# A change to a kernel

A Trainium2 kernel in Tile. Each change is traced through the code before it is run; then its result is given, and at the end why.

## The inputs

From the reference program:

~~~python
D_MODEL = 1024
BATCH = 1
SEQ = 256
DEPTH = 2
DEC_BATCH = 8
DEC_SEQ = 8
PAST_LEN = 256
PAGE_SIZE = 128
D_MIX = D_MODEL
HEAD_DIM = 64
D_ATT = (3 * D_MIX) // 8
D_REC = (3 * D_MIX) // 8
D_CONV = D_MIX - D_ATT - D_REC
N_HEADS_ATT = D_ATT // HEAD_DIM
N_HEADS_REC = D_REC // HEAD_DIM
DILATED_BRANCHES = ((128, 1), (512, 4), (2048, 16))
WIN_MAX = max(w for w, _ in DILATED_BRANCHES)
ROPE_THETA = 10000.0
CONV_WIDTH = 3
D_FF = -(-8 * D_MODEL // (3 * 256)) * 256
D_IN_PROJ = 3 * D_ATT + 4 * D_REC + 3 * D_CONV
Q_BLOCK = 128
REC_CHUNK = 64
NORM_EPS = 1e-6
kernel_name = 'hymba_dilated_hgrn2_shortconv_step'
_drawn_inputs = setup_inputs
def setup_inputs(seed: int = 0) -> dict:
    key = jax.random.key(seed)
    ks = jax.random.split(key, 20)
    wbuf = min(WIN_MAX, PAST_LEN)
    f32 = jnp.float32
    nrm = lambda k, s: jax.random.normal(k, s, f32)
    return {
        'x_prompt': nrm(ks[0], (BATCH, SEQ, D_MODEL)),
        'x_sample': nrm(ks[1], (DEC_BATCH, DEC_SEQ, D_MODEL)),
        'cache_k': nrm(ks[2], (DEPTH, DEC_BATCH, wbuf, N_HEADS_ATT, HEAD_DIM)),
        'cache_v': nrm(ks[3], (DEPTH, DEC_BATCH, wbuf, N_HEADS_ATT, HEAD_DIM)),
        'state_hgrn': 0.5 * nrm(ks[4], (DEPTH, DEC_BATCH, N_HEADS_REC, HEAD_DIM, HEAD_DIM)),
        'state_conv': nrm(ks[5], (DEPTH, DEC_BATCH, CONV_WIDTH - 1, D_CONV)),
        'c_prompt': nrm(ks[6], (BATCH, D_MODEL)),
        'c_sample': nrm(ks[7], (DEC_BATCH, D_MODEL)),
        'w_ada': 0.5 * D_MODEL ** -0.5 * nrm(ks[8], (DEPTH, D_MODEL, 6 * D_MODEL)),
        'b_ada': 0.01 * nrm(ks[9], (DEPTH, 6 * D_MODEL)),
        'w_in': D_MODEL ** -0.5 * nrm(ks[10], (DEPTH, D_MODEL, D_IN_PROJ)),
        'conv_w': CONV_WIDTH ** -0.5 * nrm(ks[11], (DEPTH, CONV_WIDTH, D_CONV)),
        'conv_b': 0.01 * nrm(ks[12], (DEPTH, D_CONV)),
        'hgrn_lb_logits': 0.5 * nrm(ks[13], (DEPTH, D_REC)),
        'hgrn_norm_w': 1.0 + 0.01 * nrm(ks[14], (DEPTH, D_REC)),
        'w_out': D_MIX ** -0.5 * nrm(ks[15], (DEPTH, D_MIX, D_MODEL)),
        'w_ffn_in': D_MODEL ** -0.5 * nrm(ks[16], (DEPTH, D_MODEL, 2 * D_FF)),
        'w_ffn_out': D_FF ** -0.5 * nrm(ks[17], (DEPTH, D_FF, D_MODEL)),
        'final_norm_w': 1.0 + 0.01 * nrm(ks[18], (D_MODEL,)),
    }
def setup_inputs(seed=0):
    import zlib
    import numpy as np
    out = dict(_drawn_inputs(seed))
    spreads = {}
    factors = {}
    for name, (base, spread) in spreads.items():
        noise = np.random.default_rng([zlib.crc32(name.encode()), seed]).standard_normal(out[name].shape)
        drawn = base * np.exp(spread * noise) if base else spread * noise
        out[name] = jnp.asarray(drawn.astype(out[name].dtype))
    for name, factor in factors.items():
        out[name] = (out[name] * factor).astype(out[name].dtype)
    return out
~~~

## The kernel

This version passes the check below. Parts that the changes do not touch are left out, as marked.

~~~python
from contextlib import ExitStack
import numpy as np
import concourse.bass as bass
import concourse.tile as tile
from concourse import mybir
from concourse._compat import with_exitstack
FT = mybir.dt.float32
FR = mybir.dt.float32r
I32 = mybir.dt.int32
AF = mybir.ActivationFunctionType
OP = mybir.AluOpType
AX = mybir.AxisListType
DEPTH, DM, SEQ, NB, DS, PAST = 2, 1024, 256, 8, 8, 256
NS = NB * DS
T = SEQ + NS
KT = DM // 128
HD = 64
DA = 384
DC = 256
NP = 3
DFF = 2816
KF = DFF // 128
DIN = 3 * DA + 4 * DA + 3 * DC
EPS = 1e-6
LEVELS = 7
RING, WSP = 7, 4
SLOT = 1024
QA, KA, VA, QR, FRG, IR, GR, BC, CC, XC = 0, 3, 6, 9, 12, 15, 18, 21, 23, 25
WIN_TILES = [t + i for t, n in ((FRG, 3), (QR, 3), (IR, 3), (KA, 3), (QA, 3), (GR, 3), (VA, 3), (CC, 2), (XC, 2), (BC, 2))
             for i in range(n)]
WFO_PARTS = ((0, 6), (6, 5), (11, 6), (17, 5))
START = {0: 0, 1: 0, 2: 0, 3: 1, 4: 1, 5: 2}
FILL = (2, 6)
ADA_UNITS = [(0, 2), (0, 4), (0, 3), (0, 5), (1, 1), (1, 0), (1, 2), (1, 4), (1, 3), (1, 5)]
# ... lines 35 to 37 left out
    def ada(n):
        for _ in range(n):
            plan.append(next(units))
# ... lines 41 to 65 left out
def trunk(ctx, tc, A):
    nc = tc.nc
    PS = bass.MemoryType.PSUM
    pinned = set()
    class Engine:
        def __init__(self, name):
            self.name, self.engine = name, getattr(nc, name)
        def __getattr__(self, op):
            f = getattr(self.engine, op)
            def call(*args, **kw):
                r = f(*args, **kw)
                if self.name in pinned:
                    tc.keep_in_program_order(r)
                return r
            return call
    V, S, G, P, D = (Engine(n) for n in ("vector", "scalar", "gpsimd", "tensor", "sync"))
    consts = ctx.enter_context(tc.tile_pool(name="consts", bufs=1))
    ring = ctx.enter_context(tc.tile_pool(name="ring", bufs=RING))
    wsp = ctx.enter_context(tc.tile_pool(name="wsp", bufs=WSP))
    work = ctx.enter_context(tc.tile_pool(name="work", bufs=2))
    psum = ctx.enter_context(tc.tile_pool(name="psum", bufs=1, space=PS))
    def ps_mm():
        return psum.tile([128, 512], FT, name="mm", tag="mm", bufs=3)
    def ps_s(shape):
        return psum.tile(list(shape), FT, name="s", tag="s", bufs=2)
    def bank_s():
        return ps_s([128, 512])
    def ps_t(shape):
        return psum.tile(list(shape), FT, name="t", tag="t", bufs=2)
    def ps_a(shape):
        return psum.tile(list(shape), FT, name="a", tag="a", bufs=1)
    def tmp(n=T):
        t = work.tile([128, T], FT, name="tmp", tag="tmp", bufs=5)
        return t[:, :n]
    def slot(e):
        kind, l, i = e
        if kind == "wfo":
            k0, n = WFO_PARTS[i % 4]
            o = 128 * (i // 4 * KF + k0)
            return A["wfo"][l, 128 * o:128 * (o + 128 * n)].rearrange("(p n) -> p n", p=128), 128 * n
        return A[{"ada": "wada", "ada0": "wada0"}.get(kind, kind)][l, i], SLOT
# ... lines 107 to 109 left out
    mh = consts.tile([128, KT, T], FR, name="mh")
    ml = consts.tile([128, KT, T], FR, name="ml")
    spare = [("win", 0, 4), ("win", 0, 5)]
    def split():
# ... lines 114 to 121 left out
        else:
            hi = wsp.tile([128, SLOT], FR, name="whi")
            lo = wsp.tile([128, SLOT], FR, name="wlo")
# ... lines 125 to 128 left out
        def low():
            V.tensor_tensor(lo[:, :n], raw[:, :n], hi[:, :n], op=OP.subtract)
            state["freed"] += 1
        return low
    def pump():
        while True:
            did = False
            i = state["load"]
            if i < len(items) and (i - state["freed"] < RING or items[i] in early_raw):
# ... lines 138 to 141 left out
                else:
                    raws[i] = ring.tile([128, SLOT], FT, name="raw")
# ... lines 144 to 156 left out
    def next_kind():
        return items[state["take"]][0] if state["take"] < len(items) else None
    def take_raw():
        pump()
        i = state["take"]
        state["take"] += 1
        return items[i], raws.pop(i)
    def free_raw(e):
        if e != ("ada0", 1, 0):
            state["freed"] += 1
        pump()
    def take(kind):
        for end in run_ada():
            end()()
        pump()
        i = state["take"]
        assert items[i][0] == kind, (items[i], kind)
        state["take"] += 1
        return ready.pop(i)
    def free(n=1):
        state["out"] -= n
        pump()
    sides, rate = [], [3]
    def tick(n=1):
        for _ in range(n):
            while sides:
                try:
                    next(sides[0])
                    break
                except StopIteration:
                    sides.pop(0)
    def finish_sides():
        while sides:
            tick()
    cT = consts.tile([128, KT, 32], FT, name="cT")
    x = consts.tile([128, KT, T], FT, name="x")
    C = {}
    def split_cols(t, cols):
        c = 0
        for name, n in cols:
            C[name] = t[:, c:c + n]
            c += n
    early_cols = [("ident", 128), ("fold", 36), ("fold0", 18), ("bada", DEPTH * 48), ("logits", 2 * NP)]
    early = consts.tile([128, sum(n for _, n in early_cols)], FT, name="early")
# ... lines 201 to 204 left out
    sil = consts.tile([128, KT, 32], FT, name="sil")
    mod = [consts.tile([128, 48, 9], FT, name=f"mod{l}") for l in range(DEPTH)]
    ada_ps = {}
    def ada_step():
# ... lines 209 to 221 left out
        def copy():
            sb = tmp(256)
            S.activation(sb, ps, AF.Copy)
            return lambda: end(sb)
        def end(sb):
# ... lines 227 to 237 left out
            for l, t0, j0, j1, one in groups:
                n = 2 * (j1 - j0)
                bb = bada[:, l, t0:t0 + n, None].to_broadcast([128, n, 9])
                V.scalar_tensor_tensor(mod[l][:, t0:t0 + n, :], pt[:, 2 * j0:2 * j1], one, bb, op0=OP.add, op1=OP.add)
        return copy
    def run_ada(n=99):
        ends = []
        while n and next_kind() in ("ada", "ada0"):
            end = ada_step()
            if end:
                ends.append(end)
            n -= 1
        return ends
    ones = consts.tile([128, 128], FT, name="ones")
    V.memset(ones, 1.0)
    bones = consts.tile([128, 128], FT, name="bones")
# ... lines 254 to 256 left out
    eps = consts.tile([128, 1], FT, name="eps")
    V.memset(eps, EPS)
    junk = consts.tile([128, 1], FT, name="junk")
    def cut(hl, n):
        hi, lo = hl
        return [(hi[:, 128 * k:128 * k + 128], lo[:, 128 * k:128 * k + 128]) for k in range(n)]
    def mm3(out, w, xs, start, stop):
        (whi, wlo), (xhi, xlo) = w, xs
        P.matmul(out, whi, xhi, start=start, stop=False)
        P.matmul(out, whi, xlo, start=False, stop=False)
        P.matmul(out, wlo, xhi, start=False, stop=stop)
    def mtile(kind, xs, order=None, bank=None, last=False):
        pieces = cut(take(kind), KT)
        ps = (bank or ps_mm)()
        for i, k in enumerate(order or range(KT)):
            mm3(ps[:, :T], pieces[k], xs[k], i == 0, i == KT - 1)
            if i % rate[0] == rate[0] - 1:
                tick()
        if not last:
            free()
        return ps
    def take3(kind):
        return [cut(take(kind), KT) for _ in range(3)]
# ... lines 280 to 293 left out
    def start(rb):
        banks = [ps_mm, ps_mm, ps_mm, lambda: ps_s([128, 512]), lambda: ps_s([128, 512]), lambda: ps_t([128, 512])]
        group, new, fill = [], [], []
        for b in range(4):
# ... lines 298 to 345 left out
    def hilo(hi, lo, src):
        S.activation(hi, src, AF.Copy)
        V.tensor_tensor(lo, src, hi, op=OP.subtract)
    sums = {}
    def add_square(k):
        if k == 0:
            sums["acc"] = work.tile([128, T], FT, name="sqacc", bufs=1)
            S.activation(sums["acc"], x[:, 0], AF.Square)
        elif k < KT - 1:
            sq = tmp()
            S.activation(sq, x[:, k], AF.Square)
            G.tensor_tensor(sums["acc"], sums["acc"], sq, op=OP.add)
        else:
            table(AF.Abs_reciprocal_sqrt, x[:, KT - 2, 0:1])
            sums["last"] = tmp()
            S.activation(sums["last"], x[:, k], AF.Square)
    def inv_rms(y, ps, width):
        S.activation(y, ps, AF.Abs_reciprocal_sqrt, bias=eps, scale=1.0 / width)
        t = tmp()
        V.scalar_tensor_tensor(t, ps, EPS * width, y, op0=OP.add, op1=OP.mult)
        V.scalar_tensor_tensor(t, t, -0.5 / width, y, op0=OP.mult, op1=OP.mult)
        V.scalar_tensor_tensor(y, t, 1.5, y, op0=OP.add, op1=OP.mult)
    def table(func, dep):
        S.activation(junk, dep, func)
    def per_seq(l, t):
        return mod[l][:, t, 1:9, None].to_broadcast([128, NB, DS])
    def seqs(ap):
        return ap.rearrange("p (b t) -> p b t", b=NB)
    hh = consts.tile([128, KT, T], FR, name="hh")
    hl = consts.tile([128, KT, T], FR, name="hl")
    h = [(hh[:, k], hl[:, k]) for k in range(KT)]
    class Modulation:
        def __init__(self, l, rb, sh, sc):
            self.l, self.rb, self.sh, self.sc, self.ts = l, rb, sh, sc, {}
        def scaled(self, k):
            self.ts[k] = tmp(SEQ)
            V.scalar_tensor_tensor(self.ts[k], x[:, k, :SEQ], mod[self.l][:, self.sc + k, 0:1], self.rb[:, :SEQ],
                                   op0=OP.mult, op1=OP.mult)
        def high(self, k):
            S.activation(hh[:, k, :SEQ], self.ts[k], AF.Identity, bias=mod[self.l][:, self.sh + k, 0:1], scale=1.0)
        def low(self, k):
            V.scalar_tensor_tensor(hl[:, k, :SEQ], self.ts[k], mod[self.l][:, self.sh + k, 0:1], hh[:, k, :SEQ],
                                   op0=OP.add, op1=OP.subtract)
        def us_seq(self, E, src, part, k0, k1, op):
            E.tensor_tensor(us_all[:, k0:k1].rearrange("p k (b t) -> p k b t", b=NB),
                            src[:, k0:k1].rearrange("p k (b t) -> p k b t", b=NB),
                            mod[self.l][:, part + k0:part + k1, 1:9, None].to_broadcast([128, k1 - k0, NB, DS]), op=op)
        def us_scale(self, E, k0, k1, first=False):
            self.us_seq(E, x[:, :, SEQ:] if first else us_all, self.sc, k0, k1, OP.mult)
        def us_shift(self, E, k0, k1):
            self.us_seq(E, us_all, self.sh, k0, k1, OP.add)
        def us_norm(self, E, k0, k1, first=True):
            E.tensor_tensor(us_all[:, k0:k1], x[:, k0:k1, SEQ:] if first else us_all[:, k0:k1],
                            self.rb[:, None, SEQ:].to_broadcast([128, k1 - k0, NS]), op=OP.mult)
        def us_high(self, k0, k1):
            S.activation(hh[:, k0:k1, SEQ:], us_all[:, k0:k1], AF.Copy)
        def us_low(self, k0, k1):
            V.tensor_tensor(hl[:, k0:k1, SEQ:], us_all[:, k0:k1], hh[:, k0:k1, SEQ:], op=OP.subtract)
    us_all = consts.tile([128, KT, NS], FT, name="us_all")
    def norm(finish, l=None, sh=None, sc=None, kind=None):
# ... lines 406 to 415 left out
        m.rb = work.tile([128, T], FT, name="rstd", bufs=1)
        inv_rms(m.rb, ps, DM)
        if kind:
            ends += run_ada(FILL[1])
            pinned.remove("tensor")
            m.us_norm(V, 0, 2, first=False)
            m.scaled(0)
            m.high(0)
            m.us_shift(V, 0, 2)
            m.us_high(0, 2)
            m.scaled(1)
            m.low(0)
            m.us_low(0, 2)
            m.high(1)
            m.low(1)
            m.us_norm(G, 2, KT, first=False)
            m.us_shift(G, 2, KT)
            folds = [end() for end in ends]
        free()
        pinned.clear()
        if not kind:
            return m.rb
        def before(k):
            if k > 1:
                m.scaled(k)
                m.high(k)
                if k == 2:
                    m.us_high(2, KT)
                m.low(k)
                if k == 2:
                    m.us_low(2, KT)
            if k == 1:
                for done in folds:
                    done()
            if k == KT - 1:
                table(AF.Silu if kind == "wfi" else AF.Sigmoid, hl[:, k, 0:1].bitcast(FT))
        return group, before
    def residual(l, g, m, ps):
        t = work.tile([128, NS], FT, name="rt")
        V.tensor_tensor(seqs(t), seqs(ps[:, SEQ:T]), per_seq(l, g + m), op=OP.mult)
        V.scalar_tensor_tensor(x[:, m, :SEQ], ps[:, :SEQ], mod[l][:, g + m, 0:1], x[:, m, :SEQ],
                               op0=OP.mult, op1=OP.add)
        V.tensor_tensor(x[:, m, SEQ:], x[:, m, SEQ:], t, op=OP.add)
        add_square(m)
    def begin():
        D.dma_start(cT, A["cT"])
        for i in (0, 4):
            D.dma_start(x[:, i:i + 4], A["xT"][:, i:i + 4])
        D.dma_start(early, A["early"])
        pump()
        S.activation(sil, cT, AF.Silu)
        ps = ps_t([128, T])
        acc = work.tile([128, T], FT, name="sqacc", bufs=1)
        for k in range(KT):
            sq = tmp() if k else acc
            S.activation(sq, x[:, k], AF.Square)
            if 0 < k < KT - 1:
                V.tensor_tensor(acc, acc, sq, op=OP.add)
        P.matmul(ps, ones, acc, start=True, stop=False)
        P.matmul(ps, ones, sq, start=False, stop=True)
        rb = work.tile([128, T], FT, name="rstd", bufs=1)
        inv_rms(rb, ps, DM)
        return rb
    late_cols = [("cos", T), ("sin", T), ("Bp", 384), ("Bs", PAST + 32), ("bmask", NB), ("sel", 64),
                 ("convw", DEPTH * 8), ("normw", DEPTH * NP), ("fnw", KT)]
    late = consts.tile([128, sum(n for _, n in late_cols)], FT, name="late")
    masks = consts.tile([128, LEVELS, 64], I32, name="masks")
    split_cols(late, late_cols)
    cos, sin, Bp, Bs, bmask, fnw = (C[n] for n in ("cos", "sin", "Bp", "Bs", "bmask", "fnw"))
    sel = C["sel"].rearrange("p (h c) -> p h c", h=2)
    convw = C["convw"].rearrange("p (l j i) -> p l j i", l=DEPTH, j=2)
    normw = C["normw"].rearrange("p (l c) -> p l c", l=DEPTH)
    AT = consts.tile([128, 2, 2, NP, 128], FT, name="AT")
    G.memset(AT, 0.0)
    ATs = consts.tile([128, NP, 64], FT, name="ATs")
    G.memset(ATs, 0.0)
    Qbd = consts.tile([128, NP, NB, 32], FT, name="Qbd")
    G.memset(Qbd, 0.0)
    lb = consts.tile([128, DEPTH, NP], FT, name="lb")
    lbc = consts.tile([128, DEPTH, NP], FT, name="lbc")
    def lower_bounds():
        mx = consts.tile([128, NP], FT, name="lmx")
        sm = consts.tile([128, 2, NP], FT, name="lsm")
        V.tensor_tensor(mx, logits[:, 0], logits[:, 1], op=OP.max)
        V.tensor_tensor(sm, logits, mx[:, None, :].to_broadcast([128, 2, NP]), op=OP.subtract)
        S.activation(sm, sm, AF.Exp)
        V.tensor_tensor(mx, sm[:, 0], sm[:, 1], op=OP.add)
        V.reciprocal(mx, mx)
        V.tensor_tensor(sm, sm, mx[:, None, :].to_broadcast([128, 2, NP]), op=OP.mult)
        V.tensor_tensor(mx, sm[:, 0], sm[:, 1], op=OP.add)
        V.tensor_tensor(lb[:, 0], sm[:, 0], sm[:, 0], op=OP.subtract)
        V.tensor_tensor(lb[:, 1], mx, sm[:, 0], op=OP.subtract)
        V.tensor_scalar(lbc, lb, -1.0, 1.0, op0=OP.mult, op1=OP.add)
    def heads(hp):
        return slice(64 * hp, 64 * hp + 64)
    def block_diagonal(q):
        for p in range(NP):
            for hp in range(2):
                G.tensor_copy(Qbd[heads(hp), p, :, 8 * hp:8 * hp + 8], seqs(q[heads(hp), p, SEQ:]))
    def hgrn(l, mp, q, f, kk, iv, ivs, s0, o, active, done):
        def level(i, Qt, Kt, sample):
            E, O = ps_s([128, 2, NP, 64]), ps_s([128, 2, NP, 64])
            for cp in range(2):
                for p in range(NP):
                    for par in range(2):
                        c = 64 * (2 * cp + par)
                        for hp, d in enumerate((E, O)):
                            P.matmul(d[heads(par), cp, p, :], Kt[heads(hp), p, c:c + 64], Qt[heads(hp), p, c:c + 64],
                                     start=True, stop=True)
            d = None
            if sample:
                d = ps_t([128, NP, 64])
                for p in range(NP):
                    for hp in range(2):
                        P.matmul(d[heads(hp), p, :], Kt[heads(hp), p, SEQ:], Qt[heads(hp), p, SEQ:],
                                 start=True, stop=True)
            return E, O, d
        def keep(i, E, O, d):
            m = masks[:, i, None, None, :].to_broadcast([128, 2, NP, 64])
            V.copy_predicated(AT[:, :, 0, :, 0:64], m, E)
            V.copy_predicated(AT[:, :, 1, :, 0:64], m, O)
            if d is not None:
                V.copy_predicated(ATs, masks[:, i, None, :].to_broadcast([128, NP, 64]), d)
        Q = mp.tile([128, NP, T], FT, name="Q1", tag="Qr", bufs=2)
        V.tensor_tensor(Q, q, f, op=OP.mult)
# ... lines 541 to 543 left out
        K, F = kk, f
        L = 1
        for i in range(1, 9):
# ... lines 547 to 549 left out
            elif i == 7:
                E, O = ps_s([128, 2, NP, 64]), ps_s([128, 2, NP, 64])
                for cp in range(2):
                    for p in range(NP):
                        for hp, d in enumerate((E, O)):
                            c = 128 * cp
                            P.matmul(d[0:64, cp, p, :], K[heads(hp), p, c:c + 64], Q[heads(hp), p, c + 64:c + 128],
                                     start=True, stop=True)
            else:
                cross = mp.tile([128, 2, NP, 128], FT, name="cross", tag="f", bufs=1)
                E, O = ps_s([128, NP, 128]), ps_s([128, NP, 128])
                for p in range(NP):
                    for hp, d in enumerate((E, O)):
                        P.matmul(d[:, p, :], K[heads(hp), p, 0:128], Q[heads(hp), p, 128:256], start=True, stop=True)
            W = T if L <= 4 else SEQ
            n = W // (2 * L)
            def halves(t):
                return t[:, :, :W].rearrange("p c (n two l) -> p c n two l", two=2, l=L)
            Fh = F[:, :, :W // L].rearrange("p c (n two) -> p c n two", two=2)
            if i < 8:
                Qn = mp.tile([128, NP, W], FT, name=f"Q{2 * L}", tag="Qr", bufs=2)
                V.tensor_tensor(halves(Qn)[:, :, :, 1], halves(Q)[:, :, :, 1],
                                Fh[:, :, :, 0, None].to_broadcast([128, NP, n, L]), op=OP.mult)
                S.activation(halves(Qn)[:, :, :, 0], halves(Q)[:, :, :, 0], AF.Copy)
            Kn = mp.tile([128, NP, W], FT, name=f"K{2 * L}", tag="Kr", bufs=2)
            V.tensor_tensor(halves(Kn)[:, :, :, 0], halves(K)[:, :, :, 0],
                            Fh[:, :, :, 1, None].to_broadcast([128, NP, n, L]), op=OP.mult)
            S.activation(halves(Kn)[:, :, :, 1], halves(K)[:, :, :, 1], AF.Copy)
            if i < 8:
                Fn = mp.tile([128, NP, W // (2 * L)], FT, name=f"F{2 * L}", bufs=1)
                V.tensor_tensor(Fn, Fh[:, :, :, 0], Fh[:, :, :, 1], op=OP.mult)
                F = Fn
                Q = Qn
            K = Kn
# ... lines 584 to 595 left out
            if L == 8:
                K8, F8 = mp.tile([128, NP, NS], FT, name="K8", bufs=1), F
# ... lines 598 to 600 left out
        osq = mp.tile([128, NP, T], FT, name="osq", tag="Qr", bufs=2)
        def out(d, c, n):
            V.tensor_copy(o[:, :, c:c + n], d)
            S.activation(osq[:, :, c:c + n], d, AF.Square)
# ... lines 605 to 607 left out
        for u in range(2 * NP):
            for j in range(4):
                b = 4 * (u % 2) + j
                P.matmul(ps[32 * j:32 * j + 32, u, :], Qbd[:, u // 2, b, :], s0[:, u // 2, b, :], start=True, stop=True)
            if u % 2:
                yield
        so = mp.tile([128, 2 * NP, 64], FT, name="so", bufs=1)
        S.activation(so, ps, AF.Copy)
        yield
        d = ps_t([128, NP, NS])
        for p in range(NP):
            for hp in range(2):
                P.matmul(d[heads(hp), p, :], ivs[heads(hp), p, :], ATs[heads(hp), p, :], start=True, stop=False,
                         skip_group_check=True)
            for g in range(2):
                for hp in range(2):
                    P.matmul(d[heads(hp), p, 32 * g:32 * g + 32], so[:, 2 * p + g, :], sel[:, hp, :], start=False, stop=True,
                             skip_group_check=True)
        out(d, SEQ, NS)
        yield
        d = ps_t([128, NP, 128])
        for p in range(NP):
            for hp in range(2):
                c = 128 * p + 64 * hp
                P.matmul(d[heads(hp), p, :], iv[:, 0, c:c + 64], AT[:, 0, hp, p, :], start=True, stop=True)
        out(d, 0, 128)
        d = ps_t([128, NP, 128])
        for p in range(NP):
            for hp in range(2):
                c = 128 * p + 64 * hp
                P.matmul(d[heads(hp), p, :], iv[:, 1, c:c + 64], AT[:, 1, hp, p, :], start=True, stop=False)
            for hp in range(2):
                c = 128 * p + 64 * hp
                P.matmul(d[heads(hp), p, :], iv[:, 0, c:c + 64], cross[:, hp, p, :], start=False, stop=True)
        out(d, 128, 128)
        yield
        KTp = mp.tile([128, 2, NP, 128], FT, name="KTp", tag="Kr", bufs=2)
        for j in range(2):
            pt = ps_t([128, NP, 128])
            for p in range(NP):
                P.transpose(pt[:, p, :], K[:, p, 128 * j:128 * j + 128], ident)
            S.activation(KTp[:, j], pt, AF.Copy)
        pt = ps_t([64, NP, 128])
        for p in range(NP):
            P.transpose(pt[:, p, :], K8[:, p, :], ident)
        KTs = mp.tile([128, NP, 64], FT, name="KTs", bufs=1)
        for hp in range(2):
            S.activation(KTs[heads(hp)], pt[:, :, 64 * hp:64 * hp + 64], AF.Copy)
        yield
        pS = ps_s([128, NP, 128])
        for p in range(NP):
            for j in range(2):
                P.matmul(pS[:, p, :], KTp[:, j, p, :], iv[:, j, 128 * p:128 * p + 128], start=j == 0, stop=j == 1)
        hs = mp.tile([128, NP, 64], FT, name="hs", bufs=1)
        for hp in range(2):
            S.activation(hs[heads(hp)], pS[heads(hp), :, 64 * hp:64 * hp + 64], AF.Copy)
        D.dma_start(A["o_hp"][l], hs)
        yield
        for p in range(NP):
            ps = ps_t([128, T])
            P.matmul(ps, bones, osq[:, p], start=True, stop=True)
            inv_rms(osq[:, p], ps, HD)
            G.tensor_tensor(o[:, p], o[:, p], osq[:, p], op=OP.mult)
            yield
        for p in range(NP):
            Vx = mp.tile([128, NB, 64], FT, name="Vx", tag="F2", bufs=1)
            G.tensor_tensor(Vx, ivs[:, p, None, :].to_broadcast([128, NB, 64]),
                            bmask[:, :, None].to_broadcast([128, NB, 64]), op=OP.mult)
            G.tensor_tensor(s0[:, p], s0[:, p], F8[:, p, SEQ // 8:, None].to_broadcast([128, NB, 64]), op=OP.mult)
            yield
            pS = ps_s([128, NB, 64])
            for hp in range(2):
                P.matmul(pS[heads(hp)].rearrange("p b d -> p (b d)"), KTs[heads(hp), p, :],
                         Vx[heads(hp)].rearrange("p b d -> p (b d)"), start=True, stop=True)
            V.tensor_tensor(s0[:, p], s0[:, p], pS, op=OP.add)
            D.dma_start(A["o_hs"][l, :, p], s0[:, p])
        done()
    def rope(dst, ps):
        rot = tmp()
        for a, b, s in ((0, 32, -1.0), (32, 0, 1.0), (64, 96, -1.0), (96, 64, 1.0)):
            S.activation(rot[a:a + 32, :], ps[b:b + 32, :T], AF.Copy, scale=s)
        V.tensor_tensor(dst, ps[:, :T], cos, op=OP.mult)
        G.tensor_tensor(rot, rot, sin, op=OP.mult)
        V.tensor_tensor(dst, dst, rot, op=OP.add)
    def softmax(mp, sc, ps, bias, parts):
        n = parts[-1][1]
        V.scalar_tensor_tensor(sc[:, :n], ps[:, :n], HD ** -0.5, bias, op0=OP.mult, op1=OP.add)
        st = mp.tile([128, 3, 2], FT, name="smst", bufs=2)
        for i, (a, b) in enumerate(parts):
            V.tensor_reduce(st[:, 0, i:i + 1], sc[:, a:b], axis=AX.X, op=OP.max, negate=True)
        for i, (a, b) in enumerate(parts):
            S.activation(sc[:, a:b], sc[:, a:b], AF.Exp, bias=st[:, 0, i:i + 1], scale=1.0,
                         accum_out=st[:, 1, i:i + 1])
        m = len(parts)
        V.reciprocal(st[:, 2, :m], st[:, 1, :m])
        for i, (a, b) in enumerate(parts):
            G.tensor_scalar(sc[:, a:b], sc[:, a:b], st[:, 2, i:i + 1], None, op0=OP.mult)
    def attention(l, q, k, v, vs, mix, active):
        with tc.tile_pool(name=f"att{l}", bufs=2) as mp:
            units = [("p", 0, p) for p in range(NP)] + [("s", g, p) for g in range(2) for p in range(NP)]
            sc, PT, po, Kc, Vc = {}, {}, {}, {}, {}
            def caches(g):
                for c in (2 * g, 2 * g + 1):
                    Kc[c] = mp.tile([128, 2, NP, PAST], FT, name="Kc", bufs=2)
                    D.dma_start(Kc[c], A["ck"][l, c])
                    Vc[c] = mp.tile([128, 2, 2, DA], FT, name="Vc", bufs=2)
                    D.dma_start(Vc[c], A["cv"][l, c])
            def scores(i):
                kind, g, p = units[i]
                sc[i] = mp.tile([128, 2, 384], FT, name="sc")
                if kind == "p":
                    pss = []
                    for hp in range(2):
                        r = heads(hp)
                        ps = ps_s([128, 384])
                        P.matmul(ps[:, 0:128], q[r, p, 0:128], k[r, p, 0:128], start=True, stop=True)
                        P.matmul(ps[:, 128:384], q[r, p, 128:256], k[r, p, 0:256], start=True, stop=True)
                        pss.append(ps)
                    for hp in range(2):
                        softmax(mp, sc[i][:, hp], pss[hp], Bp, ((0, 128), (128, 384)))
                else:
                    ps = ps_s([128, PAST + 32])
                    for j in range(4):
                        P.matmul(ps[32 * j:32 * j + 32, 0:PAST], Qbd[:, p, 4 * g + j, :],
                                 Kc[2 * g + j // 2][:, j % 2, p, :], start=True, stop=True)
                    for j in range(4):
                        P.matmul(ps[32 * j:32 * j + 32, PAST:], Qbd[:, p, 4 * g + j, :],
                                 k[:, p, SEQ + 32 * g:SEQ + 32 * g + 32], start=True, stop=True)
                    softmax(mp, sc[i][:, 0], ps, Bs, ((0, PAST + 32),))
            def flip(i):
                kind, g, p = units[i]
                PT[i] = mp.tile([128, 2, 384], FT, name="PT")
                if kind == "p":
                    for hp in range(2):
                        pt = ps_t([128, 384])
                        for j in range(3):
                            P.transpose(pt[:, 128 * j:128 * j + 128], sc[i][:, hp, 128 * j:128 * j + 128], ident)
                        S.activation(PT[i][:, hp], pt, AF.Copy)
                else:
                    pt = ps_t([128, 384])
                    for j in range(2):
                        P.transpose(pt[:, 128 * j:128 * j + 128], sc[i][:, 0, 128 * j:128 * j + 128], ident)
                    P.transpose(pt[0:32, 256:384], sc[i][:, 0, PAST:PAST + 32], ident)
                    S.activation(PT[i][:, 0, 0:256], pt[:, 0:256], AF.Copy)
                    S.activation(PT[i][32 * g:32 * g + 32, 0, 256:384], pt[0:32, 256:384], AF.Copy)
            def values(i):
                kind, g, p = units[i]
                if kind == "p":
                    oa = ps_t([128, SEQ])
                    for hp in range(2):
                        c = 128 * p + 64 * hp
                        P.matmul(oa[heads(hp), 0:128], v[:, 0, c:c + 64], PT[i][:, hp, 0:128], start=True, stop=True)
                    for hp in range(2):
                        c = 128 * p + 64 * hp
                        P.matmul(oa[heads(hp), 128:256], v[:, 0, c:c + 64], PT[i][:, hp, 128:256], start=True, stop=False)
                    for hp in range(2):
                        c = 128 * p + 64 * hp
                        P.matmul(oa[heads(hp), 128:256], v[:, 1, c:c + 64], PT[i][:, hp, 256:384], start=False, stop=True)
                    hi, lo = mix[p]
                    hilo(hi[:, :SEQ], lo[:, :SEQ], oa)
                else:
                    pv = ps_t([128, 128])
                    r = slice(32 * g, 32 * g + 32)
                    P.matmul(pv, PT[i][r, 0, 256:384], vs[r, 128 * p:128 * p + 128], start=True, stop=False,
                             skip_group_check=True)
# ... lines 773 to 778 left out
                    po[i] = mp.tile([128, 128], FT, name="po")
                    S.activation(po[i], pv, AF.Copy)
            def place(i):
# ... lines 782 to 788 left out
                for hp in range(2):
                    r = heads(hp)
                    hilo(hi[r, c:c + 32].rearrange("p (j t) -> p j t", j=4),
                         lo[r, c:c + 32].rearrange("p (j t) -> p j t", j=4),
# ... lines 793 to 812 left out
    for l in range(DEPTH):
        with tc.tile_pool(name=f"mix{l}", bufs=1) as mp:
            up = mp.tile([128, 2, SEQ + 2], FT, name="up")
            us = mp.tile([128, 2, NB, DS + 2], FT, name="us")
            c0 = mp.tile([128, 2, NB, 2], FT, name="c0")
            mix = [(mh[:, k], ml[:, k]) for k in range(KT)]
            qR = mp.tile([128, NP, T], FT, name="qR")
            kR = mp.tile([128, NP, T], FT, name="kR")
            gs = mp.tile([128, NP, T], FT, name="gs")
            cc = mp.tile([128, 2, T], FT, name="cc")
            v = mp.tile([128, 2, DA], FT, name="v")
            vs = mp.tile([64, DA], FT, name="vs")
            o = mp.tile([128, NP, T], FT, name="o")
            hstack = ExitStack()
            hpool = hstack.enter_context(tc.tile_pool(name=f"hgrn{l}", bufs=1))
            s0 = hpool.tile([128, NP, NB, 64], FT, name="s0")
            q = hpool.tile([128, NP, T], FT, name="q", tag="Qr", bufs=2)
            f = hpool.tile([128, NP, T], FT, name="f", tag="f", bufs=1)
            kk = hpool.tile([128, NP, T], FT, name="kk", tag="Kr", bufs=2)
            iv = hpool.tile([128, 2, DA], FT, name="iv")
            ivs = hpool.tile([128, NP, 64], FT, name="ivs")
            def later(t, src, dst=None):
                first = t
                while len(first.shape) > 2:
                    first = first[:, 0]
                G.tensor_copy(first[:, 0:1], hl[:, KT - 1, 0:1].bitcast(FT))
                D.dma_start(t if dst is None else dst, src)
            def conv(j):
                w = convw[:, l, j]
                for dst, tap in ((cc[:, j, :SEQ], lambda i: up[:, j, i:i + SEQ]),
                                 (seqs(cc[:, j, SEQ:]), lambda i: us[:, j, :, i:i + DS])):
                    V.tensor_scalar(dst, tap(0), w[:, 0:1], w[:, 3:4], op0=OP.mult, op1=OP.add)
                    for i in (1, 2):
                        V.scalar_tensor_tensor(dst, tap(i), w[:, i:i + 1], dst, op0=OP.mult, op1=OP.add)
            def feature_out(t, ps):
                if FRG <= t < FRG + 3:
                    p = t - FRG
                    S.activation(f[:, p], ps[:, :T], AF.Sigmoid)
                    S.activation(kk[:, p], ps[:, :T], AF.Sigmoid, scale=-1.0)
                    V.tensor_scalar(f[:, p], f[:, p], lbc[:, l, p:p + 1], lb[:, l, p:p + 1], op0=OP.mult, op1=OP.add)
                    V.tensor_scalar(kk[:, p], kk[:, p], lbc[:, l, p:p + 1], None, op0=OP.mult)
                elif QR <= t < QR + 3:
# ... lines 855 to 879 left out
            def gate_rec():
                for p in range(NP):
                    V.scalar_tensor_tensor(o[:, p], o[:, p], normw[:, l, p:p + 1], gs[:, p], op0=OP.mult, op1=OP.mult)
                    hilo(*mix[3 + p], o[:, p])
            def token_major(p, ps, dst, samples):
                a = tmp()
                S.activation(a, ps[:, :T], AF.Copy)
                pt = ps_t([128, 3, 128])
                for j in range(2):
                    P.transpose(pt[:, j, :], a[:, 128 * j:128 * j + 128], ident)
                P.transpose(pt[0:NS, 2, :], a[:, SEQ:], ident)
                S.activation(dst[:, :, 128 * p:128 * p + 128], pt[:, 0:2], AF.Copy)
                samples(p, pt[0:NS, 2, :])
            def iv_samples(p, a):
                for hp in range(2):
                    S.activation(ivs[heads(hp), p, :], a[:, 64 * hp:64 * hp + 64], AF.Copy)
            def v_samples(p, a):
                S.activation(vs[:, 128 * p:128 * p + 128], a, AF.Copy)
            if l == 0:
                early_raw["ada0", 1, 0] = s0.rearrange("p a b c -> p (a b c)")[:, :SLOT]
                pinned.update(("vector", "scalar", "tensor", "sync"))
                first = start(begin())
                pinned.clear()
                later(late, A["late"])
                later(masks.bitcast(FT), A["masks"], masks)
                later(s0, A["s0"][0])
            else:
                first = mtiles(group, h, before=before)
                later(s0, A["s0"][l])
            later(c0, A["c0"][l])
            G.memset(up[:, :, 0:2], 0.0)
# ... lines 911 to 914 left out
            def hgrn_done():
                hstack.close()
                active.remove("hgrn")
                rate[0] = 2
            def add_hgrn():
                rate[0] = 3
                active.add("hgrn")
                sides.append(hgrn(l, hpool, q, f, kk, iv, ivs, s0, o, active, hgrn_done))
            if l == 0:
                add_hgrn()
            for t in WIN_TILES[len(first):]:
# ... lines 926 to 929 left out
                if t in (IR + 2, VA + 2):
                    active.add(t)
                if t == VA + 2:
                    D.dma_start(A["o_vp"][l], v)
# ... lines 934 to 936 left out
            D.dma_start(A["o_cp"][l], up[:, :, SEQ:])
            D.dma_start(A["o_cs"][l], us[:, :, :, DS:])
            order = [6, 7, 3, 4, 5, 0, 1, 2]
            for m, ps in enumerate(mtiles(take3("wout"), mix, order, before=lambda k: finish_sides() if k == 0 else None)):
# ... lines 941 to 945 left out
        with tc.tile_pool(name=f"ffn{l}", bufs=1) as fp:
            ah = fp.tile([128, KF, T], FR, name="ah")
            al = fp.tile([128, KF, T], FR, name="al")
            act = [(ah[:, k], al[:, k]) for k in range(KF)]
            ys = fp.tile([128, 3, T], FT, name="ys")
            def gated(k, pg, pu):
                a = tmp()
                S.activation(a, pg[:, :T], AF.Silu)
                V.tensor_tensor(a, a, pu[:, :T], op=OP.mult)
                hilo(*act[k], a)
            pend = mtiles(group, h, before=before)
            for k in range(KF):
                while len(pend) < 2:
                    pend.append(mtile("wfi", h, bank=bank_s if k == 1 else None))
                gated(k, pend.pop(0), pend.pop(0))
            for m in range(KT):
                ps = ps_mm()
                for part in range(4):
                    k0, n = WFO_PARTS[part]
                    pieces = cut(take("wfo"), n)
                    for k in range(n):
                        mm3(ps[:, :T], pieces[k], act[k0 + k], k0 + k == 0, k0 + k == KF - 1)
                    if m < KT - 1 or part < 3:
                        free()
                if m < KT - 1:
                    residual(l, 40, m, ps)
                    if l == DEPTH - 1 and m >= 4:
                        S.activation(ys[:, m - 4], x[:, m], AF.Copy, scale=fnw[:, m:m + 1])
                elif l < DEPTH - 1:
                    group, before = norm(lambda: residual(l, 40, m, ps), l + 1, 0, 8, "win")
                else:
                    rb = norm(lambda: residual(l, 40, m, ps))
                    for k in (0, 1, 2, 3, 7):
                        y = tmp()
                        V.scalar_tensor_tensor(y, x[:, k], fnw[:, k:k + 1], rb, op0=OP.mult, op1=OP.mult)
                        if k == 0:
                            G.tensor_tensor(ys, ys, rb[:, None, :].to_broadcast([128, 3, T]), op=OP.mult)
                        D.dma_start(A["o_y"][:, k], y)
                    D.dma_start(A["o_y"][:, 4:7], ys)
def _constants():
    half = HD // 2
    freqs = (10000.0 ** (-np.arange(half, dtype=np.float64) / half))
    pos = np.concatenate([np.arange(SEQ), PAST + np.tile(np.arange(DS), NB)]).astype(np.float64)
    ang = np.tile(freqs, 4)[:, None] * pos[None, :]
    c = {"cos": np.cos(ang).astype(np.float32), "sin": np.sin(ang).astype(np.float32)}
    c["ident"] = np.eye(128, dtype=np.float32)
    r, n = np.arange(128)[:, None], np.arange(36)[None, :]
    c["fold"] = ((r // 32 == n // 9) & (r % 32 == n % 9)).astype(np.float32)
    n = n[:, :18]
    c["fold0"] = ((r // 64 == n // 9) & (r % 32 == n % 9)).astype(np.float32)
    def bias(d):
        n = np.zeros(d.shape)
        for win, dil in ((128, 1), (512, 4), (2048, 16)):
            n += (d >= 0) & (d <= win) & (d % dil == 0)
        return np.where(n > 0, np.log(np.maximum(n, 1)), -1e30).astype(np.float32)
    i = np.arange(128)[:, None]
    c["Bp"] = np.concatenate([bias(i - np.arange(128)[None, :]), bias(128 + i - np.arange(256)[None, :])], axis=1)
    r, n = np.arange(128), np.arange(32)
    t, j = r % DS, r // 32
    d = np.where(n[None, :] // DS == j[:, None], t[:, None] - n[None, :] % DS, -1)
    bs = np.concatenate([bias(PAST + t[:, None] - np.arange(PAST)[None, :]), bias(d)], axis=1)
    c["Bs"] = bs
    masks = np.zeros((128, LEVELS, 64), np.int32)
    s, t = (np.arange(128) % 64)[:, None], np.arange(64)[None, :]
    masks[:, 0] = s == t
    for lv in range(1, LEVELS):
        L = 2 ** (lv - 1)
        masks[:, lv] = (s // (2 * L) == t // (2 * L)) & (s % (2 * L) < L) & (t % (2 * L) >= L)
    c["masks"] = masks
    c["bmask"] = (np.arange(128)[:, None] % 64 // DS == np.arange(NB)[None, :]).astype(np.float32)
    r, c2 = np.arange(128)[:, None, None], np.arange(32)[None, None, :]
    c["sel"] = ((r // 32 == c2 // DS) & (r % 32 == DS * np.arange(2)[None, :, None] + c2 % DS)).astype(np.float32)
    return c
def _feat(a, n):
    a = a.reshape(a.shape[:-1] + (n, 128))
    return np.moveaxis(a, -1, 0)
def _layout(i):
    f = {k: np.asarray(v) for k, v in i.items()}
    d = _constants()
    xt = np.concatenate([f["x_prompt"].reshape(SEQ, DM), f["x_sample"].reshape(NS, DM)], axis=0)
    d["xT"] = xt.T.reshape(KT, 128, T).transpose(1, 0, 2)
    c = np.concatenate([f["c_prompt"], f["c_sample"], np.zeros((23, DM), np.float32)], axis=0)
    d["cT"] = c.T.reshape(KT, 128, 32).transpose(1, 0, 2)
    wa = f["w_ada"].reshape(DEPTH, KT, 128, 6, 1024)
    d["wada"] = np.stack([wa[l, :, :, p] for l, p in ADA_UNITS])
    a = wa[0, :, :, :2].reshape(4, 2, 128, 2, 4, 256)
    d["wada0"] = a.transpose(4, 0, 2, 3, 1, 5).reshape(4, 4, 128, SLOT)
    d["bada"] = _feat(f["b_ada"], 48)
    d["logits"] = _feat(f["hgrn_lb_logits"], NP)
    names = ("ident", "fold", "fold0", "bada", "logits")
    d["early"] = np.concatenate([d.pop(n).reshape(128, -1) for n in names], axis=1)
    w = f["w_in"].reshape(DEPTH, KT, 128, DIN // 128, 128)
    d["win"] = w[:, :, :, WIN_TILES].transpose(0, 3, 2, 1, 4).reshape(DEPTH, len(WIN_TILES), 128, SLOT)
    d["wout"] = f["w_out"].reshape(DEPTH, KT, 128, KT, 128).transpose(0, 3, 2, 1, 4).reshape(DEPTH, KT, 128, SLOT)
    d["wfi"] = (f["w_ffn_in"].reshape(DEPTH, KT, 128, 2, KF, 128).transpose(0, 4, 3, 2, 1, 5)
                .reshape(DEPTH, 2 * KF, 128, SLOT))
    w = f["w_ffn_out"].reshape(DEPTH, KF, 128, KT, 128)
    d["wfo"] = np.concatenate([w[:, k0:k0 + n, :, m].transpose(0, 2, 1, 3).reshape(DEPTH, -1)
                               for m in range(KT) for k0, n in WFO_PARTS], axis=1)
    ck = f["cache_k"].reshape(DEPTH, 4, 2, PAST, NP, 128)
    d["ck"] = ck.transpose(0, 1, 5, 2, 4, 3)
    cv = f["cache_v"].reshape(DEPTH, 4, 2, 2, 128, DA)
    d["cv"] = cv.transpose(0, 1, 4, 2, 3, 5)
    a = f["state_hgrn"].reshape(DEPTH, NB, NP, 2, HD, HD).transpose(0, 3, 4, 2, 1, 5)
    d["s0"] = a.reshape(DEPTH, 128, NP, NB, HD)
    d["c0"] = f["state_conv"].reshape(DEPTH, NB, 2, 2, 128).transpose(0, 4, 3, 1, 2)
    cw = np.concatenate([f["conv_w"], f["conv_b"][:, None]], axis=1)
    d["convw"] = cw.reshape(DEPTH, 4, 2, 128).transpose(3, 0, 2, 1)
    d["normw"] = _feat(f["hgrn_norm_w"], NP)
    d["fnw"] = _feat(f["final_norm_w"], KT)
    names = ("cos", "sin", "Bp", "Bs", "bmask", "sel", "convw", "normw", "fnw")
    d["late"] = np.concatenate([d.pop(n).reshape(128, -1) for n in names], axis=1)
    return {k: np.ascontiguousarray(v) for k, v in d.items()}
_OUTS = {"o_y": (128, KT, T), "o_kT": (DEPTH, 128, NP, T), "o_vp": (DEPTH, 128, 2, DA), "o_vs": (DEPTH, 64, DA),
         "o_hp": (DEPTH, 128, NP, HD), "o_hs": (DEPTH, 128, NP, NB, HD), "o_cp": (DEPTH, 128, 2, 2),
         "o_cs": (DEPTH, 128, 2, NB, 2)}
def kernel(**inputs):
    import concourse.bacc as bacc
    from concourse.bass_utils import run_bass_kernel_spmd
    arrays = _layout(inputs)
    nc = bacc.Bacc("TRN2", target_bir_lowering=False, num_devices=1)
    A = {n: nc.dram_tensor(n, a.shape, mybir.dt.from_np(a.dtype), kind="ExternalInput").ap() for n, a in arrays.items()}
    for n, s in _OUTS.items():
        A[n] = nc.dram_tensor(n, s, FT, kind="ExternalOutput").ap()
    with tile.TileContext(nc, schedule_with_timeline_sim=True) as tc:
        trunk(tc, A)
    r = run_bass_kernel_spmd(nc, [arrays], core_ids=[0]).results[0]
    y = r["o_y"].transpose(1, 0, 2).reshape(DM, T).T
    k = r["o_kT"].transpose(0, 3, 2, 1).reshape(DEPTH, T, 6, HD)
    vp = r["o_vp"].transpose(0, 2, 1, 3).reshape(DEPTH, 1, SEQ, 6, HD)
    vs = r["o_vs"].reshape(DEPTH, NB, DS, 6, HD)
    hp = r["o_hp"].transpose(0, 2, 1, 3).reshape(DEPTH, 1, 6, HD, HD)
    hs = r["o_hs"].transpose(0, 3, 2, 1, 4).reshape(DEPTH, NB, 6, HD, HD)
    cp = r["o_cp"].transpose(0, 3, 2, 1).reshape(DEPTH, 1, 2, DC)
    cs = r["o_cs"].transpose(0, 3, 4, 2, 1).reshape(DEPTH, NB, 2, DC)
    c = np.ascontiguousarray
    return (c(y[:SEQ].reshape(1, SEQ, DM)), c(y[SEQ:].reshape(NB, DS, DM)),
            c(k[:, :SEQ].reshape(DEPTH, 1, SEQ, 6, HD)), c(vp), c(hp), c(cp),
            c(k[:, SEQ:].reshape(DEPTH, NB, DS, 6, HD)), c(vs), c(hs), c(cs))
~~~

## The check

Each version is built for the chip and then run in the instruction-level simulator with its race detector on. The run must end, and the outputs must be finite and agree with the reference within bounds. A version can fail by a data race, a semaphore race, a deadlock, NaN or inf, wrong values, a read of memory that it has not written, or a refusal by the build. The simulator fills memory that was never written with NaN and refuses most reads of bytes that still belong to an earlier tile. Tile gives a tile its slot at its first write; tiles of one tag take their slots in the order in which the code first writes them, while other ready work may be reordered; a deadlock over slots is found when the kernel is built.

## Change 1, to the kernel above

~~~diff
--- before.py
+++ after.py
@@ -476,7 +476,7 @@
         rb = work.tile([128, T], FT, name="rstd", bufs=1)
         inv_rms(rb, ps, DM)
         return rb
-    late_cols = [("cos", T), ("sin", T), ("Bp", 384), ("Bs", PAST + 32), ("bmask", NB), ("sel", 64),
+    late_cols = [("cos", T), ("sin", T), ("Bp", 384), ("Bs", PAST + 32), ("bmask", 4), ("sel", 64),
                  ("convw", DEPTH * 8), ("normw", DEPTH * NP), ("fnw", KT)]
     late = consts.tile([128, sum(n for _, n in late_cols)], FT, name="late")
     masks = consts.tile([128, LEVELS, 64], I32, name="masks")
@@ -670,15 +670,17 @@
             G.tensor_tensor(o[:, p], o[:, p], osq[:, p], op=OP.mult)
             yield
         for p in range(NP):
-            Vx = mp.tile([128, NB, 64], FT, name="Vx", tag="F2", bufs=1)
-            G.tensor_tensor(Vx, ivs[:, p, None, :].to_broadcast([128, NB, 64]),
-                            bmask[:, :, None].to_broadcast([128, NB, 64]), op=OP.mult)
+            Vx = mp.tile([128, 4, 64], FT, name="Vx", tag="F2", bufs=1)
+            G.tensor_tensor(Vx, ivs[:, p, None, :].to_broadcast([128, 4, 64]),
+                            bmask[:, :, None].to_broadcast([128, 4, 64]), op=OP.mult)
             G.tensor_tensor(s0[:, p], s0[:, p], F8[:, p, SEQ // 8:, None].to_broadcast([128, NB, 64]), op=OP.mult)
             yield
             pS = ps_s([128, NB, 64])
-            for hp in range(2):
-                P.matmul(pS[heads(hp)].rearrange("p b d -> p (b d)"), KTs[heads(hp), p, :],
-                         Vx[heads(hp)].rearrange("p b d -> p (b d)"), start=True, stop=True)
+            for g in range(2):
+                for hp in range(2):
+                    r = slice(64 * hp + 32 * g, 64 * hp + 32 * g + 32)
+                    P.matmul(pS[heads(hp), 4 * g:4 * g + 4].rearrange("p b d -> p (b d)"), KTs[r, p, :],
+                             Vx[r].rearrange("p b d -> p (b d)"), start=True, stop=True)
             V.tensor_tensor(s0[:, p], s0[:, p], pS, op=OP.add)
             D.dma_start(A["o_hs"][l, :, p], s0[:, p])
         done()
@@ -1012,7 +1014,7 @@
         L = 2 ** (lv - 1)
         masks[:, lv] = (s // (2 * L) == t // (2 * L)) & (s % (2 * L) < L) & (t % (2 * L) >= L)
     c["masks"] = masks
-    c["bmask"] = (np.arange(128)[:, None] % 64 // DS == np.arange(NB)[None, :]).astype(np.float32)
+    c["bmask"] = (np.arange(128)[:, None] % 32 // DS == np.arange(4)[None, :]).astype(np.float32)
     r, c2 = np.arange(128)[:, None, None], np.arange(32)[None, None, :]
     c["sel"] = ((r // 32 == c2 // DS) & (r % 32 == DS * np.arange(2)[None, :, None] + c2 % DS)).astype(np.float32)
     return c
~~~

### Trace

1. The diff, hunk by hunk.
- Hunk 1: `("bmask", NB)` becomes `("bmask", 4)`. The `late` tile loses 4 columns and the offsets of `sel`, `convw`, `normw`, `fnw` move down by 4.
- Hunk 2a: `Vx` (SBUF, tag `F2`, `bufs=1`) goes from `[128, 8, 64]` to `[128, 4, 64]`, with both broadcasts resized.
- Hunk 2b: two matmuls with K=64, M=64, N=512 become four with K=32, M=64, N=256. They write `pS` (PSUM tag `s`, `[128, 8, 64]` fp32) and read the 32-partition slices `r` of `KTs` and `Vx`.
- Hunk 3: the host mask becomes `partition % 32 // 8 == arange(4)`, shape `[128, 4]`.

2. Do device and host agree on the `late` layout? Device columns: cos 0..320, sin 320..640, Bp 640..1024, Bs 1024..1312, bmask 1312..1316, sel 1316..1380, convw 1380..1396, normw 1396..1402, fnw 1402..1410. The host concatenates `("cos", "sin", "Bp", "Bs", "bmask", "sel", "convw", "normw", "fnw")` with widths 320, 320, 384, 288, 4, 64, 16, 6, 8, which also sums to 1410. `split_cols` takes every offset from `late_cols`, so all views move together.

3. Is `Vx` fully written and legal? `G.tensor_tensor(Vx, ivs[:, p, None, :]..., bmask[:, :, None]...)` writes all 128 × 256 elements before any matmul reads them. All three operands are in SBUF, which GpSimd can reach. `ivs` is written in `iv_samples` for both `heads(hp)`, as before. The size drops from 2048 to 1024 bytes a partition. A tag's slot is sized to its largest tile, so `F2` needs no more space than before. The order of first writes within the tag is unchanged.

4. Is the arithmetic the same? Partition 64·hp + s of `KTs` and `ivs` holds sample token s (0..63) of head hp, and token s belongs to sequence s // 8. In the old code, `out[k, b, d]` summed `KTs[s, k] · ivs[s, d]` over s with s // 8 == b. In the new code, group g covers s = 32g..32g+31 and the mask keeps `s % 32 // 8 == j`, which is sequence 4g + j. The output slice `4 * g:4 * g + 4` places it at index 4g + j. Token s=45: g=1, 13 // 8 = 1, b=5, and 45 // 8 = 5 agrees. Token s=63: g=1, j=3, b=7, which also agrees. The sums match the old ones term for term.

5. The matmul loop by hand, the same for p = 0, 1, 2. `pS` holds 8 × 64 × 4 = 2048 bytes a partition, exactly one bank.
- g=0, hp=0: r = 0:32, output partitions 0..63 (quadrants 0, 1), bytes 0..1023.
- g=0, hp=1: r = 64:96, output partitions 64..127 (quadrants 2, 3), bytes 0..1023.
- g=1, hp=0: r = 32:64, output partitions 0..63 (quadrants 0, 1), bytes 1024..2047.
- g=1, hp=1: r = 96:128, output partitions 64..127 (quadrants 2, 3), bytes 1024..2047.

Together they cover every byte of `pS`, so `V.tensor_tensor(s0[:, p], s0[:, p], pS, op=OP.add)` reads nothing unwritten.

6. Are the operands legal? `KTs[r, p, :]` is `[32, 64]` and `Vx[r]` flattened is `[32, 256]`, both fp32, and both start on the same partition. The Trainium skill, "TensorE: Matmul & The Clock Gate", allows tile positions at 0, 32, 64 and 96. It takes the row position from the operands' start partition and the column position from the output's start. The four positions are (0,0), (64,64), (32,0) and (96,64), all permitted. N=256 fits one bank. The merge `p (b d)` of four consecutive b at stride 64 is contiguous.

7. Does a later `start=True` damage an earlier result? The third matmul clears the written-bits of quadrants 0 and 1 over the whole bank, including the first matmul's columns. The Trainium skill, "PSUM — Partial Sum Buffer", states that this clears bits and leaves the data. Each matmul has `start=True, stop=True`, so nothing accumulates afterwards, and columns 0..255 keep their values for the vector read.

8. Neighbours on TensorE: can two of the four write one bank and quadrant at the same time? The old pair had row positions 0 and 64 writing quadrants 0–1 and 2–3 respectively. Those were different row tiles in one bank, but disjoint quadrants, and different quadrants of a bank may be accessed together. The new set differs:
- First and third: row tiles 0 and 32, both into quadrants 0–1 of the `pS` bank.
- Second and fourth: row tiles 64 and 96, both into quadrants 2–3.

All four have the same 32 × 64 shape, so they share one tiling mode. The same PSUM page reports that two TensorE writes from different row tiles of one mode into one bank and quadrant raise a collision error. It adds that software has to synchronise them, and that disjoint columns in a bank give no protection.

9. Is anything ordering first against third? Between them stands only the second matmul, on row tile 64 and column tile 64. The TensorE page says that matmuls in distinct row groups run concurrently, starting about 4 ns apart. Starts and ends follow program order, but one matmul need not end before the next begins. Each matmul here streams 256 columns, at least 107 ns at 2.4 GHz, so the third starts while the first is still writing. Tile gives two TensorE instructions on one bank queue order only, which is not enough across row tiles. The two only read `KTs` and `Vx`, so these operands add no wait between them. No `yield` stands between the four, so no side matmul from `mtile` is traced among them. Any ready matmul that the scheduler slips in would be filler, not a wait. The pair is unordered on one bank and quadrant.

10. Does the printed code elsewhere contradict this? In `level`, `for hp, d in enumerate((E, O))` sends row tile 0 to bank `E` and row tile 64 to bank `O`, because both write quadrants `heads(par)`. Levels 7 and 8 split the same way. Where row tiles do share a tile, as in `d[heads(hp), p, :]` with `ivs[heads(hp), p, :]`, each keeps to its own quadrants. The sample branch of `values` is partly left out and is not used here. The printed code keeps row tiles apart by bank or quadrant, and hunk 2b is the place that does not.

11. Remaining places. Tag `s` still takes one tile per p at the same point, and `F2` one per p, so slot waits are unchanged. No wait is removed with the old loop. The vector add depends on all four writes of `pS`, and the next `Vx` write waits for its four readers through Tile's tracking. `bmask` has no other printed reader.

12. Weighing. Layout, mask, shapes, coverage and values all close, so a run that ignored bank conflicts would give correct outputs. The one fault is the pair of PSUM writes from row tiles 0 and 32 (and 64 and 96) into one bank and quadrant with only queue order between them. It is first met in layer 0 at p=0 of the state update and recurs on all six trips. It is present on every schedule, since no printed line separates the two. The forecast is a PSUM bank conflict reported as a race. The less likely alternatives are a refusal at build time for the same pattern, or a pass if the detector accepts queue order.

Verdict before the run: it fails with a data race (chance of passing: 24 in 100).

### Result

The version failed with a data race.

~~~text
PsumBankConflict: PSUM bank conflict (core 0): PE WRITE(s_1514) and the earlier PE WRITE(s_1514) both use PSUM bank 7, partitions 0-31, and nothing orders them: the earlier instruction is PE instruction #816 and engine PE is only synchronized with PE instructions through #757. PSUM collision: two Tensor Engine matmuls from different row tiles (stationary operands at SBUF partitions 0 and 32, tiling mode 32x64) write the same PSUM bank quadrant (partitions 0-63 and 0-63) without ordering. The PE array runs different row tiles of one tiling mode concurrently; on trn2 this is NRT error 1004 (PSUM_COLLISION) at 4 or more fp32 columns per matmul and silently wrong sums at 1-2 columns.
Prior Instruction I-1515 :  PE Matmult out=[dt.float32@s_1514_set:[[512, 64], [1, 256]]] in=[dt.float32@Vx_1502_set:[[256, 32], [1, 256]], dt.float32@KTs_1339_set:[[192, 32], [1, 64]]] start_tensor_calc=True stop_tensor_calc=True tile_size=(32, 64) tile_position=(0, 0) 
Current Instruction I-1517 :  PE Matmult out=[dt.float32@s_1514_set+256:[[512, 64], [1, 256]]] in=[dt.float32@Vx_1502_set+8192:[[256, 32], [1, 256]], dt.float32@KTs_1339_set+6144:[[192, 32], [1, 64]]] start_tensor_calc=True stop_tensor_calc=True tile_size=(32, 64) tile_position=(32, 0) 
~~~

## Trying a fix

Steps 8 and 9 found this fault: `s_1514` is `pS`, I-1515 is g=0, hp=0 at tile position (0, 0), and I-1517 is g=1, hp=0 at (32, 0), both writing partitions 0-63 of bank 7. Each `g` needs its own PSUM tile.

~~~diff
--- before.py
+++ after.py
@@ -676,11 +676,11 @@
             G.tensor_tensor(s0[:, p], s0[:, p], F8[:, p, SEQ // 8:, None].to_broadcast([128, NB, 64]), op=OP.mult)
             yield
-            pS = ps_s([128, NB, 64])
             for g in range(2):
+                pS = ps_s([128, 4, 64])
                 for hp in range(2):
                     r = slice(64 * hp + 32 * g, 64 * hp + 32 * g + 32)
-                    P.matmul(pS[heads(hp), 4 * g:4 * g + 4].rearrange("p b d -> p (b d)"), KTs[r, p, :],
+                    P.matmul(pS[heads(hp)].rearrange("p b d -> p (b d)"), KTs[r, p, :],
                              Vx[r].rearrange("p b d -> p (b d)"), start=True, stop=True)
-            V.tensor_tensor(s0[:, p], s0[:, p], pS, op=OP.add)
+                V.tensor_tensor(s0[:, p, 4 * g:4 * g + 4], s0[:, p, 4 * g:4 * g + 4], pS, op=OP.add)
             D.dma_start(A["o_hs"][l, :, p], s0[:, p])
         done()
~~~

Row tiles 0 and 64 now share one bank in disjoint quadrants, and row tiles 32 and 96 share another. Tag `s` takes two tiles a trip instead of one, within its two slots, as `E` and `O` already do. Each is released by its own add, and a reused slot waits for that add. The two adds cover all eight sequences before the DMA. A slot deadlock through left-out lines is the remaining, small risk. Chance of passing: 93 in 100.

The patched version passed the check.

The run confirms that the `g` groups pass in separate PSUM tiles; the patched version was not run on a chip. The patch cures the fault: row tiles 0 and 32 no longer share a bank without order, and likewise 64 and 96. It keeps the 4-column mask, the half-size `Vx` and the 32-partition slices. It gives up a slot: each trip takes both slots of tag `s`, and one add becomes two. The printed code shows no other place to mend.

## Why change 1 failed

The deciding rule stands in the message and in the Trainium skill, "PSUM — Partial Sum Buffer": different row tiles of one tiling mode must not write one bank and quadrant unordered, and queue order is not enough. Before the change, `pS[heads(hp)]` gave each row tile quadrants of its own. A chip would be harmed: at 256 columns that page gives error 1004 (chip not run).

The trace in hindsight. The cause was reached correctly, and steps 8 and 9 decided it. The `late` total of 1410, the 2048-byte bank and the 107 ns for 256 columns recount correctly. Step 12's doubts are settled: the build accepted the kernel and the detector rejected queue order. The pair of row tiles 64 and 96 is likely a second conflict, unreported; the patched version separates it too. That version keeps `Vx` and the mask, and its pass supports steps 2 to 4. Step 12's "first met in layer 0 at p=0" is likely; the message names neither.

To carry over. When a change splits a matmul's contraction into slices of fewer than 128 partitions, list for each new matmul its operand start partition and the PSUM bank and quadrants it writes. Two different row tiles of one tiling mode that meet in one bank and quadrant with only queue order between them conflict, even with disjoint columns. Separate PSUM tiles, as in the patch, are one cure; disjoint quadrants or a real wait between the two writes also meet the rule.
